# A change to a kernel

A Trainium2 kernel in raw Bass. Each change is traced through the code before it is run; then its result is given, and at the end why.

## The inputs

From the reference program:

~~~python
D_MODEL = 1024
BATCH = 1
SEQ = 512
DEPTH = 2
HEAD_DIM = 128
RET_HEADS = D_MODEL // (2 * HEAD_DIM)
RET_DK = HEAD_DIM
RET_DV = HEAD_DIM
HGRN_HEADS = D_MODEL // (2 * HEAD_DIM)
HGRN_DK = HEAD_DIM
HGRN_DV = HEAD_DIM
RET_WIDTH = RET_HEADS * RET_DV
HGRN_WIDTH = HGRN_HEADS * HGRN_DV
MIX_WIDTH = RET_WIDTH + HGRN_WIDTH
RET_QK_W = RET_HEADS * RET_DK
HGRN_QK_W = HGRN_HEADS * HGRN_DK
SPLIT_SIZES = (RET_QK_W, RET_QK_W, RET_WIDTH, RET_WIDTH,
               HGRN_QK_W, HGRN_QK_W, HGRN_WIDTH, HGRN_WIDTH)
IN_COLS = sum(SPLIT_SIZES)
D_FF = 2816
CONV_WIDTH = 3
CHUNK = 64
ROPE_BASE = 10000.0
EPS = 1e-6
N_MOD = 6
PLE_DIM = 256
HEAD_DIM_2 = 64
N_Q_HEADS = 16
N_KV_HEADS = 4
Q_PER_KV = N_Q_HEADS // N_KV_HEADS
WINDOW = 128
BLOCK = 128
ROPE_THETA = 10000.0
ATT_Q = N_Q_HEADS * HEAD_DIM_2
ATT_KV = N_KV_HEADS * HEAD_DIM_2
RW_HEADS = 16
RW_HEAD = 64
RW_DIM = RW_HEADS * RW_HEAD
DECAY_RANK = 64
ICLR_RANK = 64
GATE_RANK = 160
FFN_DIM = 2816
CONV_W = 3
def setup_inputs(seed=0):
    out = dict(first_inputs(seed))
    for name, value in second_inputs(seed + 1).items():
        if name != "x":
            out[name + "_2"] = value
    return out
def setup_inputs(seed=0):
    import zlib
    import numpy as np
    out = dict(_drawn_inputs(seed))
    spreads = {}
    factors = {'ret_norm_w': 6.259,
     'hgrn_norm_w': 5.295,
     'hgrn_lb_logits': 8.0,
     'norm2_w': 2.92,
     'conv_b': 8.0,
     'att_sinks_2': 4.739,
     'rw_gn_b_2': 4.947,
     'conv_b_2': 4.929}
    for name, (base, spread) in spreads.items():
        noise = np.random.default_rng([zlib.crc32(name.encode()), seed]).standard_normal(out[name].shape)
        drawn = base * np.exp(spread * noise) if base else spread * noise
        out[name] = __import__('jax').numpy.asarray(drawn.astype(out[name].dtype))
    for name, factor in factors.items():
        out[name] = (out[name] * factor).astype(out[name].dtype)
    return out
~~~

## The kernel

This version passes the check below. Parts that the changes do not touch are left out, as marked.

~~~python
from contextlib import ExitStack
import numpy as np
import concourse.bass as bass
from concourse import mybir
F32 = mybir.dt.float32
F32R = mybir.dt.float32r
I32 = mybir.dt.int32
ALU = mybir.AluOpType
ACT = mybir.ActivationFunctionType
AX = mybir.AxisListType
P = 128
D = 1024
S = 512
KD = D // P
DEPTH = 2
EPS = 1e-6
GN_EPS = 64e-5
FF = 2816
KF = FF // P
class Steps:
    def __init__(self, eng, own):
        self.eng, self.own, self.count, self.last = eng, own, 0, None
    def do(self, ins, signal=None):
        if signal is None:
            self.count += 1
            signal = (self.own, self.count)
        ins.then_inc(signal[0], 1)
        self.last = signal
        return signal
    def settle(self):
        if self.last is not None:
            self.eng.wait_ge(*self.last)
class Stage:
    def __init__(self, run, ctx, tag):
        self.run, self.nc, self.ctx, self.tag, self.sems = run, run.nc, ctx, tag, []
        self.index = len(run.stages)
        run.stages.append(self)
        if self.index >= 2:
            for s in run.stages[self.index - 2].sems:
                run.nc.release_semaphore(s)
    def sb(self, name, shape, dt=F32):
        return self.ctx.enter_context(self.nc.sbuf_tensor(f"{self.tag}_{name}", shape, dt))
# ... lines 43 to 62 left out
class Ring:
    COLS, FLAGS = 4096, 8
    def __init__(self, sc):
        self.hi, self.lo = sc.sb("w_hi", [P, self.COLS], F32R), sc.sb("w_lo", [P, self.COLS], F32R)
        self.hi_in = [sc.sem(f"w_hi_in{i}") for i in range(self.FLAGS)]
        self.lo_in = [sc.sem(f"w_lo_in{i}") for i in range(self.FLAGS)]
        self.neg_made, self.used = sc.sem("w_neg_made"), sc.sem("w_used")
        self.pieces, self.at, self.negated = [], 0, 0
    def append(self, src, width, flush):
        size = 512 if width <= 512 else 1024
        self.at = -(-self.at // size) * size
        end = self.at + size - self.COLS
        before = sum(p[2] < end for p in self.pieces)
        self.pieces.append((src, width, self.at, before, flush))
        self.at += size
    def span(self, n):
        at, width = self.pieces[n][2] % self.COLS, self.pieces[n][1]
        return slice(at, at + width)
    def landed(self, n):
        return 16 * (n // self.FLAGS + 1)
    def load_high(self, pool, n):
        src, _, _, before, _ = self.pieces[n]
        if before:
            pool.wait_ge(self.used, before)
        pool.dma_start(self.hi[:, self.span(n)], src).then_inc(self.hi_in[n % self.FLAGS], 16)
    def add_raw(self, pool, n):
        pool.wait_ge(self.neg_made, n + 1)
        pool.dma_start(self.lo[:, self.span(n)], self.pieces[n][0], accum_op=ALU.add)\
            .then_inc(self.lo_in[n % self.FLAGS], 16)
# ... lines 92 to 98 stand in the diff
        while added < len(self.pieces):
            self.add_raw(pool, added)
            added += 1
    def negate(self, st, upto):
        while self.negated <= min(upto, len(self.pieces) - 1):
            n = self.negated
            self.negated += 1
            s = self.span(n)
            st.eng.wait_ge(self.hi_in[n % self.FLAGS], self.landed(n))
            st.do(st.eng.activation(self.lo[:, s], self.hi[:, s].bitcast(F32), ACT.Copy, scale=-1.0),
                  (self.neg_made, n + 1))
def halved(units, count):
    out = [(i, src[:, 512 * h:512 * h + 512], 512, False) for h in range(2) for i, (src, _) in enumerate(units[:count])]
    out += [(i + count, src, width, i == 0) for i, (src, width) in enumerate(units[count:])]
    return out
def whole_units(units):
    return [(i, src, width, False) for i, (src, width) in enumerate(units)]
class Weights:
    def __init__(self, ring, stream):
        self.ring, self.hi, self.lo, self.base = ring, ring.hi, ring.lo, len(ring.pieces)
        self.widths, self.last = [], {}
        for i, (unit, src, width, flush) in enumerate(stream):
            ring.append(src, width, flush)
            self.widths.append(width)
            self.last[unit] = self.base + i + 1
        self.count = len(stream)
        self.taken = 0
        start = ring.pieces[self.base][2]
        own = [p[2] - start for p in ring.pieces[self.base:]]
        self.early, self.head = sum(at < 3072 for at in own), sum(at < 4096 for at in own)
    def done(self, units):
        return self.ring.used, self.last[units - 1]
    def high(self, st, unit):
        self.ring.negate(st, self.last[min(unit + 1, max(self.last))] - 1)
# ... lines 133 to 139 left out
    def blocks(self, pe, out, hh, hl, k0=0, first=True, last=True, ready=None):
        s, ks = self.take(pe), self.widths[self.taken - 1] // P
        for k in range(ks):
            a = slice(s + k * P, s + (k + 1) * P)
            if ready is not None:
                ready(k0 + k)
            pe.matmul(out, self.hi[:, a], hh[:, k0 + k, :], start=first and k == 0, stop=False)
            pe.matmul(out, self.hi[:, a], hl[:, k0 + k, :], start=False, stop=False)
            mm = pe.matmul(out, self.lo[:, a], hh[:, k0 + k, :], start=False, stop=last and k == ks - 1)
            if k == ks - 1:
                mm.then_inc(self.ring.used, 1)
            yield k
    def project(self, pe, out, hh, hl, k0=0, first=True, last=True, between=None, ready=None):
        for k in self.blocks(pe, out, hh, hl, k0, first, last, ready):
            if between is not None:
                between(k)
    def project_tokens(self, pe, outs, hh, hl, u, cols, hi_ready=None, lo_ready=None, after=None):
        s = self.take(pe)
        nk = D // cols
        for j in range(nk):
            k, b = u * nk + j, slice(s + j * cols, s + (j + 1) * cols)
            if hi_ready is not None:
                hi_ready(k)
            for t, out in enumerate(outs):
                a = slice(t * P, (t + 1) * P)
                pe.matmul(out, hh[:, k, a], self.hi[:, b], start=k == 0, stop=False)
                pe.matmul(out, hh[:, k, a], self.lo[:, b], start=False, stop=False)
            if lo_ready is not None:
                lo_ready(k)
            for t, out in enumerate(outs):
                a = slice(t * P, (t + 1) * P)
                mm = pe.matmul(out, hl[:, k, a], self.hi[:, b], start=False, stop=k == KD - 1)
            if j == nk - 1:
                mm.then_inc(self.ring.used, 1)
            if after is not None:
                after(k)
    def project_group(self, pe, outs, hh, hl, edge):
        for h in range(2):
            at = [self.take(pe) for _ in outs]
            for j in range(4):
                k = 4 * h + j
                edge.wait(pe, "hi", k + 1)
                for s, out in zip(at, outs):
                    a = slice(s + j * P, s + (j + 1) * P)
                    pe.matmul(out, self.hi[:, a], hh[:, k, :], start=k == 0, stop=False)
                    pe.matmul(out, self.lo[:, a], hh[:, k, :], start=False, stop=False)
                edge.wait(pe, "lo", k + 1)
                for s, out in zip(at, outs):
                    a = slice(s + j * P, s + (j + 1) * P)
                    mm = pe.matmul(out, self.hi[:, a], hl[:, k, :], start=False, stop=k == KD - 1)
                    if j == 3:
                        mm.then_inc(self.ring.used, 1)
class Edge:
    SUMS = {"sq": 8, "acc": 7, "sum": 1, "r": 1}
    TWICE = {"sq": 16, "acc": 14, "sum": 2, "r": 2}
    KINDS = {"first": {**SUMS, "xn": 8, "hi": 8, "h": 8, "lo": 8},
             "plain": {**SUMS, "x": 8, "xn": 8, "hi": 8, "h": 8, "lo": 8},
             "final": {**TWICE, "x": 16, "hi": 8, "lo": 8},
             "post": {**TWICE, "x": 8, "hi": 8, "lo": 8},
             "bare": {**SUMS, "x": 8, "hi": 8, "lo": 8},
             "last": {**SUMS, "x": 8},
             "again": {"xn": 8, "hi": 8, "lo": 8}}
    def __init__(self, run, kind):
        self.run, self.sems, self.base = run, run.edge_sems, dict(run.edge_base)
        for name, n in self.KINDS[kind].items():
            run.edge_base[name] += n
# ... lines 206 to 209 left out
    def hi_ready(self, pe):
        return lambda k: self.wait(pe, "hi", k + 1)
    def lo_ready(self, pe):
        return lambda k: self.wait(pe, "lo", k + 1)
    def act_square(self, st, k, src, part=0):
        if k >= 2:
            self.wait(st.eng, "acc", 7 * part + k - 1)
        st.settle()
        st.do(st.eng.activation(self.run.w[:, k % 2, :], src, ACT.Square), self.sig("sq", 8 * part + k + 1))
    def dve_acc(self, st, k, part=0):
        acc, w = self.run.acc, self.run.w[:, k % 2, :]
        self.wait(st.eng, "sq", 8 * part + k + 1)
# ... lines 222 to 226 left out
        st.do(ins, self.sig("acc", 7 * part + k + 1))
    def pe_sum(self, pe, part=0):
        bank, ones = self.run.banks[6], self.run.ones
        self.wait(pe, "acc", 7 * part + 7)
        pe.matmul(bank[:, :], ones[:, :], self.run.acc[:, :], start=True, stop=False)
        self.wait(pe, "sq", 8 * part + 8)
        pe.matmul(bank[:, :], ones[:, :], self.run.w[:, 1, :], start=False, stop=True)\
            .then_inc(self.sems["sum"], 1)
    def act_rstd(self, st, part=0):
        run = self.run
        st.settle()
        st.do(st.eng.activation(run.spare[:, 0:1], run.eps[:, 0:1], ACT.Ln))
        self.wait(st.eng, "sum", part + 1)
# ... lines 240 to 242 left out
        st.do(st.eng.activation(run.rstd[:, :], run.rstd[:, :], ACT.Exp, scale=-0.5), self.sig("r", part + 1))
    def dve_norm(self, st):
        run = self.run
        self.wait(st.eng, "r", 1)
        for k in range(KD + 1):
# ... lines 248 to 251 left out
            if k:
                self.wait(st.eng, "h", k)
                st.do(st.eng.tensor_tensor(run.hl[:, k - 1, :], run.w[:, (k - 1) % 3, :],
                                           run.hh[:, k - 1, :].bitcast(F32), ALU.subtract), self.sig("lo", k))
    def act_affine(self, st, k, scale, shift):
        run = self.run
        w = run.w[:, k % 3, :]
        self.wait(st.eng, "xn", k + 1)
        st.do(st.eng.activation(run.hh[:, k, :], w, ACT.Identity, scale=scale[:, k:k + 1], bias=shift[:, k:k + 1]),
              self.sig("hi", k + 1))
        st.settle()
        st.do(st.eng.activation(w, w, ACT.Identity, scale=scale[:, k:k + 1], bias=shift[:, k:k + 1]),
              self.sig("h", k + 1))
    def dve_add(self, st, k, y, gain):
        run = self.run
# ... lines 267 to 271 left out
        st.do(st.eng.scalar_tensor_tensor(out=run.x[:, k, :], in0=y, scalar=gain[:, k:k + 1], in1=run.x[:, k, :],
                                          op0=ALU.mult, op1=ALU.add), self.sig("x", k + 1))
    def dve_final(self, st, k, gain):
        run = self.run
# ... lines 276 to 278 left out
        st.do(st.eng.scalar_tensor_tensor(out=run.x[:, k, :], in0=run.x[:, k, :], scalar=gain[:, k:k + 1],
                                          in1=run.rstd[:, :], op0=ALU.mult, op1=ALU.mult), self.sig("x", 8 + k + 1))
    def act_high(self, st, k, scale, after=0):
        run = self.run
        self.wait(st.eng, "x", after + k + 1)
        st.settle()
        st.do(st.eng.activation(run.hh[:, k, :], run.x[:, k, :], ACT.Identity,
                                scale=1.0 if scale is None else scale[:, k:k + 1]), self.sig("hi", k + 1))
    def dve_low(self, st, k, scale):
        run = self.run
        self.wait(st.eng, "hi", k + 1)
        st.settle()
        hh, x = run.hh[:, k, :].bitcast(F32), run.x[:, k, :]
        if scale is None:
            ins = st.eng.tensor_tensor(run.hl[:, k, :], x, hh, ALU.subtract)
        else:
            ins = st.eng.scalar_tensor_tensor(out=run.hl[:, k, :], in0=x, scalar=scale[:, k:k + 1], in1=hh,
                                              op0=ALU.mult, op1=ALU.subtract)
        st.do(ins, self.sig("lo", k + 1))
    def dve_again(self, st, scale):
        run = self.run
        for k in range(KD + 1):
            if k < KD:
                st.settle()
                st.do(st.eng.tensor_tensor(run.w[:, k % 3, :], run.x[:, k, :], run.rstd[:, :], ALU.mult),
                      self.sig("xn", k + 1))
            if k:
                self.wait(st.eng, "hi", k)
                st.settle()
                st.do(st.eng.scalar_tensor_tensor(out=run.hl[:, k - 1, :], in0=run.w[:, (k - 1) % 3, :],
                                                  scalar=scale[:, k - 1:k], in1=run.hh[:, k - 1, :].bitcast(F32),
                                                  op0=ALU.mult, op1=ALU.subtract), self.sig("lo", k))
    def act_again(self, st, scale):
        run = self.run
        for k in range(KD):
            self.wait(st.eng, "xn", k + 1)
            st.settle()
# ... lines 316 to 324 stand in the diff
        self.steps, self.groups = len(sources), len(sources) // 4
    def load(self, sp, d):
        if d >= self.SLOTS:
            sp.wait_ge(self.added, d - self.SLOTS + 1)
        sp.dma_start(self.raw[:, d % self.SLOTS, :, :], self.src[d]).then_inc(self.loaded[d % self.SLOTS], 16)
    def add(self, st, d):
        g, c = d // 4, self.run.c_act
        row = self.rows[:, g % 2, :]
        st.eng.wait_ge(self.loaded[d % self.SLOTS], 16 * (d // self.SLOTS + 1))
        if d % 4 == 0 and g >= 2:
            st.eng.wait_ge(self.used, g - 1)
        for j in range(2):
            k = 2 * (d % 4) + j
            w = self.raw[:, d % self.SLOTS, j, :]
            st.settle()
            if k == 0:
                ins = st.eng.tensor_scalar(row, w, c[:, 0:1], None, ALU.mult)
            else:
                ins = st.eng.scalar_tensor_tensor(out=row, in0=w, scalar=c[:, k:k + 1], in1=row, op0=ALU.mult,
                                                  op1=ALU.add)
            st.do(ins, (self.added, d + 1) if j else None)
    def product(self, pe, g):
        pe.wait_ge(self.added, 4 * g + 4)
        for j in range(4):
            mm = pe.matmul(self.run.banks[7][:, 4 * g + j:4 * g + j + 1], self.rows[:, g % 2, j * P:(j + 1) * P],
                           self.run.ones[:, 0:1], start=True, stop=True)
        mm.then_inc(self.used, 1)
A_COLS = {"norm1": 8, "norm2": 8, "ret_w": 4, "hgrn_w": 4, "lb0": 4, "lb1": 4, "lsel": 1, "ada_b": 48,
          "conv0": KF, "conv1": KF, "conv2": KF, "conv_b": KF}
RW = 1024
B_COLS = {"norm_mix_pre": 8, "mu_r": 8, "mu_k": 8, "mu_v": 8, "mu_wa": 1, "mu_g": 2, "w0": 8, "a0": 8, "k_k": 8,
          "k_a": 8, "r_k": 8, "gn_w": 8, "gn_b": 8, "norm_mix_post": 8, "norm_ffn_pre": 8, "conv0": 2 * KF,
          "conv1": 2 * KF, "conv2": 2 * KF, "conv_b": 2 * KF, "norm_ffn_post": 8, "norm_ple": 8}
def offsets(cols):
    at, out = 0, {}
    for name, n in cols.items():
        out[name] = (at, at + n)
        at += n
    return out, at
A_AT, A_N = offsets(A_COLS)
B_AT, B_N = offsets(B_COLS)
HEADS = 4
LEVELS = 7
def rope_tables(run, st, pos_i, ang, turns, wrap, col, ready, made):
    dve = st.eng
    two_pi = 2.0 * np.pi
    hi = np.float32(6.28125)
    mid = np.float32(np.round((two_pi - float(hi)) * 2.0 ** 20) / 2.0 ** 20)
    low = np.float32(two_pi - float(hi) - float(mid))
    magic = float(np.float32(1.5 * 2 ** 23))
    pi = float(np.float32(3.1415925))
    def op(ins):
# ... lines 377 to 384 left out
    for part in (hi, mid, low):
        op(dve.scalar_tensor_tensor(out=ang[:, :], in0=turns[:, :], scalar=-float(part), in1=ang[:, :],
# ... lines 387 to 389 left out
    op(dve.tensor_tensor(turns[:, :], turns[:, :], wrap[:, :], ALU.subtract))
    op(dve.tensor_scalar(turns[:, :], turns[:, :], pi, -pi, ALU.min, ALU.max))
    st.do(dve.tensor_scalar(ang[:, :], ang[:, :], pi, -pi, ALU.min, ALU.max), (ready, 1))
def prologue(run, io, edge, nxt):
    with ExitStack() as ctx:
        sc = Stage(run, ctx, "pro")
        ada = Ada(sc, run, [io["ada"][0, g, d] for g in range(4) for d in range(4)], slots=8)
# ... lines 397 to 405 left out
        def _(sp):
# ... lines 407 to 409 left out
            for d in range(8):
                ada.load(sp, d)
# ... lines 412 to 418 left out
            for d in range(8, 16):
                ada.load(sp, d)
# ... lines 421 to 440 left out
        def _(dve):
            st = Steps(dve, own_v)
            for i, value in enumerate((EPS, 10.0 * float(np.log(2.0)), GN_EPS, 0.5)):
# ... lines 444 to 453 left out
            for d in range(16):
                ada.add(st, d)
# ... lines 456 to 460 left out
            dve.wait_ge(ada.used, 4)
# ... lines 462 to 468 left out
        def _(pe):
            pe.wait_ge(run.const_in, run.CONSTS)
            for g in range(4):
                ada.product(pe, g)
# ... lines 473 to 479 left out
def mixer_a(run, io, l, ws, edge, after, nxt):
    with ExitStack() as ctx:
        sc = Stage(run, ctx, f"ma{l}")
        x, banks, mods, par = run.x, run.banks, run.mods, run.par_a[:, l, :]
# ... lines 484 to 486 left out
        ada = Ada(sc, run, [io["ada"][0, g, d] for g in range(4, 12) for d in range(4)]) if l == 0 else None
# ... lines 488 to 491 left out
        raw, sw = sc.sb("raw", [P, 2, S]), sc.sb("sw", [P, 2, S])
# ... lines 493 to 507 left out
        diff, qk = raw, sw
# ... lines 509 to 537 left out
        def _(sp):
# ... lines 539 to 544 left out
            for d in range(ada.steps if ada else 0):
                ada.load(sp, d)
            sc.leave(sp)
        @block.scalar
        def _(act):
# ... lines 550 to 617 left out
            for G in range(9):
                J = G - 1
                for u in range(3):
# ... lines 621 to 647 left out
                    elif G < 4:
# ... lines 649 to 651 left out
                        st.do(act.activation(raw[:, u, :], banks[i % 2][:, :], ACT.Copy), (p_free, i + 1))
                        st.settle()
                        act.dma_start(sw[0:64, u, :], raw[64:128, u, :]).then_inc(sw_in[u], 16)
                        act.dma_start(sw[64:128, u, :], raw[0:64, u, :]).then_inc(sw_in[u], 16)
# ... lines 656 to 681 left out
        def _(pe):
# ... lines 683 to 776 left out
            for G in range(8):
                for u in range(3):
# ... lines 779 to 784 left out
                    ws.project(pe, banks[i % 2][:, :], hh, hl, between=between)
                    for g in range(ada.groups if ada else 0):
                        if ada_at(4 * g + 3) == i:
                            ada.product(pe, g)
# ... lines 789 to 796 left out
            for rest in early:
                for _ in rest:
                    pass
            for n in range(2, KD):
                after.wait(pe, "x", n - 1)
                ws.project(pe, banks[n % 2][:, :], mh, ml)
# ... lines 803 to 805 left out
        def lower_bounds(st):
# ... lines 807 to 813 left out
            st.do(dve.tensor_tensor(lbw[:, 0, :], lbw[:, 0, :], lbt[:, :], ALU.subtract))
            st.settle()
            st.do(dve.tensor_tensor(lbw[:, 1, :], lbw[:, 1, :], lbt[:, :], ALU.subtract), (lbd_made, 1))
# ... lines 817 to 826 left out
            st.do(dve.tensor_tensor(lbt[:, :], lbt[:, :], lbw[:, 0, :], ALU.subtract))
# ... lines 828 to 842 left out
        def head_out(st, H, weight, i):
# ... lines 844 to 853 left out
            st.do(dve.tensor_tensor(ml[:, H, :], merged[:, :], mh[:, H, :].bitcast(F32), ALU.subtract),
# ... lines 855 to 861 left out
        def rotate(st, h, u):
# ... lines 863 to 865 left out
            st.do(dve.tensor_tensor(r, raw[:, u, :], cos[:, :], ALU.mult))
# ... lines 867 to 870 left out
        def forget(st, h, i):
# ... lines 872 to 877 left out
            st.do(dve.tensor_tensor(ln_a[:, :], ln_a[:, :], ln_b[:, :], ALU.subtract))
# ... lines 879 to 887 left out
        def sub(st, h, li):
# ... lines 889 to 893 left out
            st.do(dve.tensor_tensor(dl, end, left, ALU.subtract))
            st.settle()
            st.do(dve.tensor_tensor(dr, right, end, ALU.subtract), (d_made, g + 1))
# ... lines 897 to 935 left out
        def _(dve):
# ... lines 937 to 946 left out
            for G in range(9):
                J = G - 1
                for u in range(3):
                    i = 3 * G + u
                    for d in range(ada.steps if ada else 0):
                        if ada_at(d) == i:
                            ada.add(st, d)
# ... lines 954 to 992 left out
                        forget(st, G - 4, i)
                    else:
                        times_sigmoid(st, qin[(G - 4) % 2])
                        sub(st, G - 4, 1)
                        sub(st, G - 4, 2)
                        mul(st, G - 4, 1)
            if ada:
                dve.wait_ge(ada.used, ada.groups)
                st.settle()
                at = A_AT["ada_b"][0]
                st.do(dve.tensor_tensor(mods[:, 0, 16:48], banks[7][:, 0:32], par[:, at + 16:at + 48], ALU.add))
            for n in range(KD):
                dve.wait_ge(*ws.done(first_out + n + 1))
                st.settle()
                st.do(dve.scalar_tensor_tensor(out=x[:, n, :], in0=banks[n % 2][:, :], scalar=mods[:, l, 16 + n:17 + n],
                                               in1=x[:, n, :], op0=ALU.mult, op1=ALU.add), after.sig("x", n + 1))
                if n:
                    after.dve_acc(st, n - 1)
            st.settle()
            sc.leave(dve)
def units_fa(io, l):
    return halved([(io["a_wgv"][l, n], D) for n in range(2 * KF)] + down_units(io["a_wd"], l), 4)
def ffn_a(run, io, l, ws, edge, after, nxt):
    with ExitStack() as ctx:
# ... lines 1017 to 1024 stand in the diff
                                                sc.sem("v_free"))
        lo_made = sc.sem("y_lo_made")
        own_a, own_v = sc.sem("own_a"), sc.sem("own_v")
        block = run.block
# ... lines 1029 to 1035 stand in the diff
            if ada:
                for d in range(ada.steps):
                    ada.load(sp, d)
            sc.leave(sp)
        @block.scalar
        def _(act):
            st = Steps(act, own_a)
            edge.act_rstd(st)
            for k in range(KD):
                edge.act_affine(st, k, run.scale, mods[:, l, 24:32])
                if k == 1:
                    ws.first_pieces(st, 8)
            sc.enter(act)
            for j in range(KF + 1):
                if j < KF:
                    ws.high(st, 2 * j + 2)
                    act.wait_ge(*ws.done(2 * j + 1))
                    if j >= 2:
                        act.wait_ge(conv_made, j - 1)
                    st.settle()
                    st.do(act.activation(a_in[:, j % 2, 2:S + 2], banks[j % 2][:, :], ACT.Copy), (a_made, j + 1))
                if j >= 1:
                    act.wait_ge(conv_made, j)
                    st.settle()
                    st.do(act.activation(conv[:, (j - 1) % 2, :], conv[:, (j - 1) % 2, :], ACT.Silu,
                                         bias=col("conv_b", j - 1)), (silu_made, j))
            for n in range(KD):
                ws.high(st, 2 * KF + 3 * n + 3)
                if n == KD - 1:
                    nxt.first_pieces(st, nxt.early)
                after.wait(act, "x", n + 1)
                after.act_square(st, n, x[:, n, :])
            st.settle()
            sc.leave(act)
        @block.tensor
        def _(pe):
            ws.project_group(pe, [banks[b][:, :] for b in (0, 2, 1, 3)], hh, hl, edge)
            sc.enter(pe)
            for j in range(2, KF):
                pe.wait_ge(a_made, j - 1)
                ws.project(pe, banks[j % 2][:, :], hh, hl)
                pe.wait_ge(v_free, j - 1)
                ws.project(pe, banks[2 + j % 2][:, :], hh, hl)
                for g in range(ada.groups if ada else 0):
                    if ada_at(4 * g + 3) + 3 == j:
                        ada.product(pe, g)
# ... lines 1082 to 1090 stand in the diff
        @block.vector
        def _(dve):
            st = Steps(dve, own_v)
            st.do(dve.tensor_scalar(run.scale[:, :], mods[:, l, 32:40], 1.0, None, ALU.add))
            st.settle()
            st.do(dve.tensor_tensor(run.scale[:, :], run.scale[:, :], par[:, A_AT["norm2"][0]:A_AT["norm2"][1]], ALU.mult))
            edge.dve_norm(st)
            sc.enter(dve)
            st.settle()
            st.do(dve.memset(a_in[:, :, 0:2], 0.0))
            for j in range(KF + 1):
                if j < KF:
                    b = j % 2
                    dve.wait_ge(a_made, j + 1)
                    st.settle()
                    st.do(dve.tensor_scalar(conv[:, b, :], a_in[:, b, 0:S], col("conv0", j), None, ALU.mult))
                    st.settle()
                    st.do(dve.scalar_tensor_tensor(out=conv[:, b, :], in0=a_in[:, b, 1:S + 1], scalar=col("conv1", j),
                                                   in1=conv[:, b, :], op0=ALU.mult, op1=ALU.add))
                    st.settle()
                    st.do(dve.scalar_tensor_tensor(out=conv[:, b, :], in0=a_in[:, b, 2:S + 2], scalar=col("conv2", j),
                                                   in1=conv[:, b, :], op0=ALU.mult, op1=ALU.add), (conv_made, j + 1))
                if j >= 1:
                    i = j - 1
                    dve.wait_ge(silu_made, j)
                    dve.wait_ge(*ws.done(2 * j))
                    st.settle()
# ... lines 1118 to 1126 stand in the diff
                        ada.add(st, d)
            if ada:
                dve.wait_ge(ada.used, ada.groups)
                st.settle()
                at = A_AT["ada_b"][0]
                st.do(dve.tensor_tensor(mods[:, 1, :], banks[7][:, 0:48], run.par_a[:, 1, at:at + 48], ALU.add))
            for n in range(KD):
                dve.wait_ge(*ws.done(2 * KF + 3 * (n + 1)))
                st.settle()
                st.do(dve.scalar_tensor_tensor(out=x[:, n, :], in0=banks[4 + n % 2][:, :],
                                               scalar=mods[:, l, 40 + n:41 + n], in1=x[:, n, :],
                                               op0=ALU.mult, op1=ALU.add), after.sig("x", n + 1))
                if n:
                    after.dve_acc(st, n - 1)
            st.settle()
            sc.leave(dve)
def down_units(w, l):
    out = []
    for n in range(KD):
        for k0 in range(0, KF, KD):
            k1 = min(k0 + KD, KF)
            out.append((w[l, n][:, k0 * P:k1 * P], (k1 - k0) * P))
    return out
PAIRS = 8
# ... lines 1151 to 1153 left out
def sigmoid_steps(st, dst, src, signal, half, bias=0.0, free=None):
    act = st.eng
    st.settle()
    st.do(act.activation(dst, src, ACT.Tanh, scale=0.5, bias=bias), free)
    st.settle()
    st.do(act.activation(dst, dst, ACT.Identity, scale=0.5, bias=half), signal)
# ... lines 1160 to 1163 left out
def units_at(io, l):
# ... lines 1165 to 1170 left out
    return stream + [(4 + n, src, D, n == 0) for n, src in enumerate(rest)]
def attention_b(run, io, l, ws, edge, again, nxt, mixed):
    with ExitStack() as ctx:
        sc = Stage(run, ctx, f"at{l}")
        half = run.eps[:, 3:4]
        banks, par = run.banks, run.par_b[:, l, :]
# ... lines 1177 to 1179 left out
        raw, sw, rot = sc.sb("raw", [P, 2, S]), sc.sb("sw", [P, 2, S]), sc.sb("rot", [P, 2, S])
# ... lines 1181 to 1210 left out
        def _(act):
# ... lines 1212 to 1241 left out
            for n in range(20):
# ... lines 1243 to 1250 left out
                if n < 12:
# ... lines 1252 to 1255 left out
                    st.do(act.activation(raw[:, b, :], bank_of(i)[:, :], ACT.Copy), (p_free, i + 1))
                    st.settle()
                    for q in range(4):
                        act.dma_start(sw[32 * q:32 * q + 32, b, :], raw[32 * (q ^ 1):32 * (q ^ 1) + 32, b, :])\
# ... lines 1260 to 1279 left out
        def _(pe):
            def slot(t):
                if t < T:
# ... lines 1283 to 1288 left out
                    for g in range(2):
                        rows = slice(64 * g, 64 * g + 64)
                        for j in range(2):
                            ib = 2 * f + j
                            mm = pe.matmul(banks[2 + g][:, 256 * j:256 * (j + 1)], rot[rows, p % 2, ib * P:(ib + 1) * P],
                                           kpad[rows, kb, ib * P:(ib + 2) * P], start=True, stop=True)
# ... lines 1295 to 1323 left out
            for h in range(2):
                at = [ws.take(pe) for _ in range(3)]
                for j in range(4):
                    k = 4 * h + j
                    tile, cols = slice(j * P, (j + 1) * P), slice(at[2] + j * 256, at[2] + (j + 1) * 256)
                    edge.wait(pe, "hi", k + 1)
                    for u in range(2):
                        a = slice(at[u] + j * P, at[u] + (j + 1) * P)
                        pe.matmul(banks[u][:, :], ws.hi[:, a], hh[:, k, :], start=k == 0, stop=False)
                        pe.matmul(banks[u][:, :], ws.lo[:, a], hh[:, k, :], start=False, stop=False)
                    for t in range(4):
                        a = slice(t * P, (t + 1) * P)
                        pe.matmul(banks[2 + t][:, 0:256], hh[:, k, a], ws.hi[:, cols], start=k == 0, stop=False)
                        pe.matmul(banks[2 + t][:, 0:256], hh[:, k, a], ws.lo[:, cols], start=False, stop=False)
                    edge.wait(pe, "lo", k + 1)
                    for u in range(2):
                        a = slice(at[u] + j * P, at[u] + (j + 1) * P)
                        mm = pe.matmul(banks[u][:, :], ws.hi[:, a], hl[:, k, :], start=False, stop=k == KD - 1)
                        if j == 3:
                            mm.then_inc(ws.ring.used, 1)
                    for t in range(4):
                        a = slice(t * P, (t + 1) * P)
                        mm = pe.matmul(banks[2 + t][:, 0:256], hl[:, k, a], ws.hi[:, cols], start=False, stop=k == KD - 1)
                    if j == 3:
                        mm.then_inc(ws.ring.used, 1)
            edge.pe_sum(pe, 1)
            sc.enter(pe)
            for n in range(4, 20):
# ... lines 1352 to 1368 left out
                ws.project(pe, bank_of(i)[:, :], hh, hl, between=between)
            pe.wait_ge(ol_made, 8)
            pe.wait_ge(t_kept, 32)
            for m in range(8):
                if m >= 4:
                    pe.wait_ge(y_free, m - 3)
                ws.project(pe, banks[2 + m % 4][:, :], oh, ol)
# ... lines 1376 to 1379 left out
        def _(dve):
# ... lines 1381 to 1392 left out
            def stats(t):
# ... lines 1394 to 1407 left out
                st.do(dve.tensor_tensor(es[:, b, :], sink[:, 4 * p:4 * p + 4], mx[:, b, :], ALU.subtract))
                st.settle()
                st.do(dve.tensor_scalar(nmx[:, b, :], mx[:, b, :], -1.0, None, ALU.mult), (stat_made, t + 1))
            def slot(t):
# ... lines 1412 to 1415 left out
                if t >= 5 and t % 2 == 1:
# ... lines 1417 to 1419 left out
                    st.do(dve.tensor_tensor(ol[:, p, :], banks[6][:, :], oh[:, p, :].bitcast(F32), ALU.subtract),
# ... lines 1421 to 1429 left out
            def rotate(nr):
# ... lines 1431 to 1436 left out
                st.do(dve.tensor_tensor(r, raw[:, b, :], cos[:, :], ALU.mult))
# ... lines 1438 to 1467 left out
def rwkv_b(run, io, l, ws, again, nxt, y_all):
    with ExitStack() as ctx:
        sc = Stage(run, ctx, f"rw{l}")
        half = run.eps[:, 3:4]
        banks, par = run.banks, run.par_b[:, l, :]
# ... lines 1473 to 1546 left out
        def _(pe):
# ... lines 1548 to 1589 left out
            again.wait(pe, "lo", KD)
            for n in range(3):
                if n == 2:
                    sc.enter(pe)
                ws.project(pe, claim("low", n), hh, hl)
            ws.project(pe, claim("k", 0), hh, hl)
            for p in range(PAIRS + 1):
# ... lines 1597 to 1603 left out
                else:
# ... lines 1605 to 1611 left out
                    ws.project(pe, claim("r", p), hh, hl, between=lambda k: chain_on(1 + (k == 3)))
# ... lines 1613 to 1615 left out
                    ws.project(pe, claim("v", p), hh, hl, between=lambda k: chain_on(1 + (k in (2, 5))))
# ... lines 1617 to 1626 left out
                    for j, (lhs, rh) in enumerate(((a, at_[:, b2, :]), (at_[:, b2, :], a), (kt, at_[:, b2, :]),
# ... lines 1628 to 1636 left out
                    for j, src in enumerate((v, e0, e1)):
# ... lines 1638 to 1681 left out
        def _(act):
# ... lines 1683 to 1690 left out
            def post(p, part):
                if part == 0:
# ... lines 1693 to 1713 left out
            for p in range(PAIRS + 1):
# ... lines 1715 to 1766 left out
                if p < PAIRS:
                    for j, dst in enumerate((vt, bt, ktt)):
# ... lines 1769 to 1787 left out
        def _(dve):
            st = Steps(dve, own_v)
            def do(ins, signal=None):
                st.do(ins, signal)
                st.settle()
# ... lines 1793 to 1806 left out
            def shift(f, name, p, dst, mu):
                dve.wait_ge(*read(name, p))
                do(dve.tensor_tensor(dst, z[:, f % 2, 0:S], z[:, f % 2, 1:S + 1], ALU.subtract))
# ... lines 1810 to 1821 left out
            for p in range(PAIRS + 1):
# ... lines 1823 to 1828 left out
                else:
# ... lines 1830 to 1838 left out
                    do(dve.tensor_tensor(lw[:, :], cum[:, :], lw[:, :], ALU.subtract), (c_made, p + 1))
                    step(4)
                    dve.wait_ge(asig, p + 1)
                    do(dve.tensor_scalar(kp[:, :], a[:, :], 1.0, col("k_a", p), ALU.subtract, ALU.mult))
# ... lines 1843 to 1929 left out
def mix_b(run, io, l, ws, edge, nxt, mixed, y_all):
    with ExitStack() as ctx:
        sc = Stage(run, ctx, f"mx{l}")
        half = run.eps[:, 3:4]
        banks, par = run.banks, run.par_b[:, l, :]
        hh, hl = run.hh, run.hl
        yh, yl = sc.sb("y_hi", [P, KD, S], F32R), sc.sb("y_lo", [P, KD, S], F32R)
# ... lines 1937 to 1980 left out
        def _(pe):
            def gate(m):
                if m >= 2:
                    pe.wait_ge(g_free, m - 1)
                ws.project(pe, banks[4 + m % 2][:, :], hh, hl)
            gate(0)
            sc.enter(pe)
            for m in range(KD):
# ... lines 1989 to 1992 left out
                ready = (lambda k: pe.wait_ge(yl_made, k + 1)) if m == 0 else None
                ws.project(pe, banks[2 + m % 2][:, :], yh, yl, ready=ready)
            for m in range(KD):
                if m >= 2:
                    pe.wait_ge(z_made, m - 1)
                ready = (lambda k: pe.wait_ge(ml_made, k + 1)) if m == 0 else None
                ws.project(pe, banks[m % 2][:, :], mh, ml, ready=ready)
# ... lines 2000 to 2003 left out
        def _(dve):
            st = Steps(dve, own_v)
            sc.enter(dve)
            for k in range(KD):
                st.settle()
                st.do(dve.tensor_copy(yh[:, k, :], y_all[:, k, :]))
                st.settle()
                st.do(dve.tensor_tensor(yl[:, k, :], y_all[:, k, :], yh[:, k, :].bitcast(F32), ALU.subtract),
                      (yl_made, k + 1))
            for m in range(KD):
# ... lines 2014 to 2023 left out
                st.do(dve.tensor_tensor(ml[:, m, :], mixed[:, m, :], mh[:, m, :].bitcast(F32), ALU.subtract),
# ... lines 2025 to 2040 left out
def units_fb(io, l):
    return halved([(io["b_wup"][l, n], D) for n in range(2 * KF)] + down_units(io["b_wd"], l), 4)
def ffn_b(run, io, l, ws, edge, after, nxt):
    with ExitStack() as ctx:
        sc = Stage(run, ctx, f"fb{l}")
        banks, par = run.banks, run.par_b[:, l, :]
        hh, hl = run.hh, run.hl
        col = b_columns(par)
        yh, yl = sc.sb("y_hi", [P, KF, S], F32R), sc.sb("y_lo", [P, KF, S], F32R)
# ... lines 2050 to 2056 left out
        lo_made, z_made = sc.sem("y_lo_made"), sc.sem("z_made")
# ... lines 2058 to 2065 left out
        def _(act):
            st = Steps(act, own_a)
            sc.enter(act)
            for j in range(KF):
# ... lines 2070 to 2074 left out
            for m in range(KD):
                ws.high(st, 2 * KF + 3 * m + 3)
                if m == KD - 1:
                    nxt.first_pieces(st, nxt.early)
                act.wait_ge(*ws.done(2 * KF + 3 * (m + 1)))
# ... lines 2080 to 2083 left out
        def _(pe):
# ... lines 2085 to 2087 left out
            for n in range(4, 2 * KF):
                pe.wait_ge(a_free, n - 3)
                ws.project(pe, banks[n % 4][:, :], hh, hl)
            for m in range(KD):
                if m >= 2:
                    pe.wait_ge(z_made, m - 1)
                for part, k0 in enumerate(range(0, KF, KD)):
                    ready = (lambda k: pe.wait_ge(lo_made, k + 1)) if m == 0 else None
                    ws.project(pe, banks[4 + m % 2][:, :], yh, yl, k0=k0, first=part == 0, last=part == 2, ready=ready)
            pe.wait_ge(*ws.done(2 * KF + 3 * KD))
            sc.leave(pe)
        @block.vector
        def _(dve):
            st = Steps(dve, own_v)
            def do(ins, signal=None):
                st.do(ins, signal)
                st.settle()
# ... lines 2105 to 2107 left out
            def finish(j):
# ... lines 2109 to 2112 left out
                do(dve.tensor_copy(yh[:, j, :], y[:, j % 2, :]))
                do(dve.tensor_tensor(yl[:, j, :], y[:, j % 2, :], yh[:, j, :].bitcast(F32), ALU.subtract),
                   (lo_made, j + 1))
            for n in range(2 * KF):
# ... lines 2117 to 2126 left out
            finish(KF - 1)
# ... lines 2128 to 2139 left out
def units_pl(io, l):
    units = [(io["b_wple"][l, n], D) for n in range(2)] + [(io["b_p"][l].rearrange("p k s -> p (k s)"), D)]
    units += [(io["b_wpg"][l, n], D) for n in range(KD)]
    return [(i, src, width, i == 4) for i, (src, width) in enumerate(units)]
def ple_b(run, io, l, ws, edge, after, nxt):
    with ExitStack() as ctx:
        sc = Stage(run, ctx, f"pl{l}")
        x, banks, par = run.x, run.banks, run.par_b[:, l, :]
# ... lines 2148 to 2153 left out
        out_done = sc.sem("out_done") if nxt is None else None
# ... lines 2155 to 2160 left out
        def _(sp):
            sc.enter_and_clear(sp)
            if nxt is None:
# ... lines 2164 to 2210 left out
        def _(pe):
# ... lines 2212 to 2214 left out
            for m in range(KD):
# ... lines 2216 to 2219 left out
                for k in range(2):
                    a = slice(s + (2 * (m % 4) + k) * P, s + (2 * (m % 4) + k + 1) * P)
                    b = slice(p + k * S, p + (k + 1) * S)
                    pe.matmul(out, ws.hi[:, a], ws.hi[:, b], start=k == 0, stop=False)
                    pe.matmul(out, ws.hi[:, a], ws.lo[:, b], start=False, stop=False)
                    mm = pe.matmul(out, ws.lo[:, a], ws.hi[:, b], start=False, stop=k == 1)
                if m == 3:
                    mm.then_inc(ws.ring.used, 1)
                elif m == KD - 1:
                    mm.then_inc(ws.ring.used, 2)
# ... lines 2230 to 2232 left out
            for k in range(KD):
                edge.wait(pe, "lo", k + 1)
                for u, s in enumerate((a, b)):
                    t = slice(s + k * P, s + (k + 1) * P)
                    pe.matmul(banks[4 + u][:, :], ws.hi[:, t], hh[:, k, :], start=k == 0, stop=False)
                    pe.matmul(banks[4 + u][:, :], ws.hi[:, t], hl[:, k, :], start=False, stop=False)
                    mm = pe.matmul(banks[4 + u][:, :], ws.lo[:, t], hh[:, k, :], start=False, stop=k == KD - 1)
                    if k == KD - 1:
                        mm.then_inc(ws.ring.used, 1)
            sc.enter(pe)
            for m in range(2, KD):
                pe.wait_ge(g_free, m - 1)
                ws.project(pe, banks[4 + m % 2][:, :], hh, hl)
# ... lines 2246 to 2270 left out
        sc = Stage(run, ctx, "fn")
# ... lines 2272 to 2312 left out
class Run:
    CONSTS = 16 * (3 + 2 * DEPTH)
    def __init__(self, nc, ctx, block):
        self.nc, self.block, self.stages = nc, block, []
        def sb(name, shape, dt=F32):
            return ctx.enter_context(nc.sbuf_tensor(name, shape, dt))
        def sem(name):
            return ctx.enter_context(nc.semaphore(name))
        self.sb, self.sem = sb, sem
        self.banks = [ctx.enter_context(nc.psum_tensor(f"bank{i}", [P, 512], F32)) for i in range(8)]
        self.x = sb("x", [P, KD, S])
        self.hh, self.hl = sb("h_hi", [P, KD, S], F32R), sb("h_lo", [P, KD, S], F32R)
        self.w, self.acc, self.rstd = sb("w", [P, 3, S]), sb("acc", [P, S]), sb("rstd", [P, S])
        self.c_act = sb("c_act", [P, KD])
        self.mods, self.scale, self.final_w = sb("mods", [P, DEPTH, 48]), sb("scale", [P, KD]), sb("final_w", [P, KD])
        self.ones, self.eye = sb("ones", [P, P]), sb("eye", [P, P])
        self.eps, self.spare = sb("eps", [P, 4]), sb("spare", [P, 4])
        self.par_a, self.par_b = sb("par_a", [P, DEPTH, A_N]), sb("par_b", [P, DEPTH, B_N])
        self.b_cos, self.b_sin = sb("b_cos", [P, S]), sb("b_sin", [P, S])
        self.left, self.cleared, self.const_in = sem("left"), sem("cleared"), sem("const_in")
        self.edge_sems = {n: sem(f"edge_{n}_made") for n in ("x", "sq", "acc", "sum", "r", "xn", "hi", "h", "lo")}
        self.edge_base = {n: 0 for n in self.edge_sems}
def layer_b(run, io, l, ws, edges, nxt):
    with ExitStack() as ctx:
        mixed = ctx.enter_context(run.nc.sbuf_tensor(f"mixed{l}", [P, KD, S], F32))
        attention_b(run, io, l, ws["at", l], edges["at", l], edges["rw", l], ws["rw", l], mixed)
        y_all = ctx.enter_context(run.nc.sbuf_tensor(f"y_all{l}", [P, KD, S], F32))
# ... lines 2340 to 2343 left out
def program(nc, io):
    with ExitStack() as ctx:
        block = ctx.enter_context(nc.Block())
        run = Run(nc, ctx, block)
        ring = Ring(run)
        ws, edges = {}, {}
        for l in range(DEPTH):
            ws["ma", l] = Weights(ring, units_ma(io, l))
            ws["fa", l] = Weights(ring, units_fa(io, l))
            edges["ma", l] = Edge(run, "plain" if l else "first")
            edges["fa", l] = Edge(run, "plain")
        for l in range(DEPTH):
# ... lines 2356 to 2360 left out
            edges["end", l] = Edge(run, "post" if l + 1 < DEPTH else "last")
        prologue(run, io, edges["ma", 0], ws["ma", 0])
        for l in range(DEPTH):
            mixer_a(run, io, l, ws["ma", l], edges["ma", l], edges["fa", l], ws["fa", l])
            last = l + 1 == DEPTH
            ffn_a(run, io, l, ws["fa", l], edges["fa", l], edges["at", 0] if last else edges["ma", l + 1],
                  ws["at", 0] if last else ws["ma", l + 1])
# ... lines 2368 to 2405 left out
def arrays_a(inp):
# ... lines 2407 to 2413 left out
    ada = inp["ada_w"].reshape(DEPTH, 4, 2, P, 12, S).transpose(0, 4, 1, 3, 2, 5)
    ada_b = feature_cols(inp["ada_b"])
    gv = np.stack([tiles(inp["w_gate"]), tiles(inp["w_val"])], 2).reshape(DEPTH, 2 * KF, P, D)
# ... lines 2417 to 2424 left out
    out = {"x": np.ascontiguousarray(inp["x"][0].T.reshape(KD, P, S).transpose(1, 0, 2)), "c": feature_cols(inp["c"])[0],
           "ada": ada, "a_wv": wv, "a_wh": wh, "a_wo": tiles(inp["w_out"]),
# ... lines 2427 to 2436 left out
    io = {n[3:]: nc.dram_tensor(n, a.shape, mybir.dt.from_np(a.dtype), kind="ExternalInput").ap()
          for n, a in arrays.items()}
# ... lines 2439 to 2442 left out
def constants_b():
# ... lines 2444 to 2446 left out
    row = np.arange(P)
    freq = np.stack([inv[row % half], np.where(row % 64 < half, -1.0, 1.0)], 1).astype(f)
# ... lines 2449 to 2452 left out
    first = np.where(inside & (j >= P), 0.0, -1e30)
    band = np.concatenate([first, later, later], 1).astype(f)
# ... lines 2455 to 2461 left out
    bones = (row[:, None] // 64 == row[None, :] // 64).astype(f)
# ... lines 2463 to 2465 left out
def arrays_b(inp):
# ... lines 2467 to 2481 left out
    inter = [h * KF + j for j in range(KF) for h in range(2)]
# ... lines 2483 to 2487 left out
    for i, n in enumerate(("mu_r", "mu_k", "mu_v")):
# ... lines 2489 to 2512 left out
~~~

## The check

Each version is built for the chip and then run in the instruction-level simulator with its race detector on. The run must end, and the outputs must be finite and agree with the reference within bounds. A version can fail by a data race, a semaphore race, a deadlock, NaN or inf, wrong values, a read of memory that it has not written, or a refusal by the build. The simulator fills memory that was never written with NaN and refuses most reads of bytes that still belong to an earlier tile.

## Change 1, to the kernel above

~~~diff
--- before.py
+++ after.py
@@ -92,7 +92,7 @@
     def stream(self, pool):
         added = 0
         for n, piece in enumerate(self.pieces):
-            while added < (n if piece[4] else n - 2):
+            while added < (n if piece[4] else n - 1):
                 self.add_raw(pool, added)
                 added += 1
             self.load_high(pool, n)
@@ -316,9 +316,9 @@
             st.do(st.eng.activation(run.hh[:, k, :], run.w[:, k % 3, :], ACT.Identity, scale=scale[:, k:k + 1]),
                   self.sig("hi", k + 1))
 class Ada:
-    def __init__(self, sc, run, sources, slots=2):
+    def __init__(self, sc, run, sources, slots=2, raw=None):
         self.run, self.src, self.SLOTS = run, sources, slots
-        self.raw = sc.sb("ada_raw", [P, slots, 2, S])
+        self.raw = sc.sb("ada_raw", [P, slots, 2, S]) if raw is None else raw
         self.rows = sc.sb("ada_rows", [P, 2, S])
         self.loaded = [sc.sem(f"ada_loaded{i}") for i in range(slots)]
         self.added, self.used = sc.sem("ada_added"), sc.sem("ada_used")
@@ -1017,8 +1017,12 @@
         sc = Stage(run, ctx, f"fa{l}")
         x, banks, mods, par = run.x, run.banks, run.mods, run.par_a[:, l, :]
         hh, hl = run.hh, run.hl
-        yh, yl = sc.sb("y_hi", [P, KF, S], F32R), sc.sb("y_lo", [P, KF, S], F32R)
-        ada = Ada(sc, run, [io["ada"][1, g, d] for g in range(12) for d in range(4)], slots=1) if l == 0 else None
+        yh = [sc.sb("y_hi0", [P, 2 * KD, S], F32R), sc.sb("y_hi1", [P, KF - 2 * KD, S], F32R)]
+        yl0 = sc.sb("y_lo0", [P, 2 * KD, S], F32R)
+        with run.nc.sbuf_tensor(f"fa{l}_ada_raw", [P, 3, 2, S], F32) as raw:
+            pass
+        yl = [yl0, sc.sb("y_lo1", [P, KF - 2 * KD, S], F32R)]
+        ada = Ada(sc, run, [io["ada"][1, g, d] for g in range(12) for d in range(4)], 3, raw) if l == 0 else None
         a_in = sc.sb("a_in", [P, 2, S + 2])
         conv, y = sc.sb("conv", [P, 2, S]), run.w
         a_made, conv_made, silu_made, v_free = (sc.sem("a_made"), sc.sem("conv_made"), sc.sem("silu_made"),
@@ -1029,7 +1033,7 @@
         def col(name, i):
             return par[:, A_AT[name][0] + i:A_AT[name][0] + i + 1]
         def ada_at(d):
-            return 1 + d * 18 // 48
+            return d // 3
         @block.sync
         def _(sp):
             sc.enter_and_clear(sp)
@@ -1082,9 +1086,10 @@
             for n in range(KD):
                 if n >= 2:
                     after.wait(pe, "x", n - 1)
-                for part, k0 in enumerate(range(0, KF, KD)):
-                    ready = (lambda k: pe.wait_ge(lo_made, k + 1)) if n == 0 else None
-                    ws.project(pe, banks[4 + n % 2][:, :], yh, yl, k0=k0, first=part == 0, last=part == 2, ready=ready)
+                for part in range(3):
+                    ready = (lambda k: pe.wait_ge(lo_made, 2 * KD * (part // 2) + k + 1)) if n == 0 else None
+                    ws.project(pe, banks[4 + n % 2][:, :], yh[part // 2], yl[part // 2], k0=KD * (part % 2),
+                               first=part == 0, last=part == 2, ready=ready)
             pe.wait_ge(*ws.done(2 * KF + 3 * KD))
             sc.leave(pe)
             after.pe_sum(pe)
@@ -1118,9 +1123,10 @@
                     st.do(dve.tensor_tensor(y[:, i % 2, :], banks[2 + i % 2][:, :], conv[:, i % 2, :], ALU.mult),
                           (v_free, j))
                     st.settle()
-                    st.do(dve.tensor_copy(yh[:, i, :], y[:, i % 2, :]))
-                    st.settle()
-                    st.do(dve.tensor_tensor(yl[:, i, :], y[:, i % 2, :], yh[:, i, :].bitcast(F32), ALU.subtract),
+                    hi, lo = (t[i // (2 * KD)][:, i % (2 * KD), :] for t in (yh, yl))
+                    st.do(dve.tensor_copy(hi, y[:, i % 2, :]))
+                    st.settle()
+                    st.do(dve.tensor_tensor(lo, y[:, i % 2, :], hi.bitcast(F32), ALU.subtract),
                           (lo_made, j))
                 for d in range(ada.steps if ada else 0):
                     if ada_at(d) == j:
~~~

### Trace

1. The diff, hunk by hunk.
- `Ring.stream`: the unflushed threshold for `add_raw` goes from `n - 2` to `n - 1`; touches `neg_made`, `hi_in`, `lo_in`.
- `Ada.__init__`: an optional `raw` buffer replaces the allocated one.
- `ffn_a` allocation: `yh` and `yl` split into 16 and 6 blocks; `fa{l}_ada_raw` `[P, 3, 2, S]` is opened and closed before `y_lo1`; slots go from 1 to 3.
- `ada_at(d)`: `1 + d * 18 // 48` becomes `d // 3`; it places `ada.add` on the vector engine and `ada.product` on the tensor engine.
- Down projection: `k0` becomes local to each half, and the `lo_made` index gets `2 * KD * (part // 2)`.
- Vector write of the hi and lo parts: indices `i // 16` and `i % 16`.

2. Ring. Before `load_high(n)`, `add_raw` now runs for pieces up to `n - 2`. It waits `neg_made >= n - 1`. Can that wait starve the queue? Negating piece `n - 2` needs only `hi_in` of that piece, which was loaded two trips earlier. Negations run in piece order, and a consumer of piece `n` needs piece `n`'s own negation anyway, so `n - 2` must already be negated by then. For n = 5: pieces 0..3 are added, piece 4 is loaded but not added. No cycle comes out of the printed lines.

3. Shared buffer. `raw` is 3 * 2 * 512 * 4 = 12288 bytes per partition. `y_lo1` is 6 * 512 * 4 = 12288 bytes. If the allocator reuses the released range, they coincide. Who writes first? `ada.add` reads `raw` for d = 47 at j = 47 // 3 = 15. The first `y_lo1` write is i = 16, so j = 17, on the same vector engine, behind `st.settle()`. Each add waits for its `loaded` flag, so every load has landed by then. The order is closed by `st.eng.wait_ge(self.loaded[d % self.SLOTS], 16 * (d // self.SLOTS + 1))` together with the settle chain. Space shrinks by the 4096 bytes of the old one-slot buffer.

4. Slots. `load(d)` for d >= 3 waits `added >= d - 2`. For d = 3 this needs add 0, and for d = 47 it needs `added >= 45`. Semaphore values for slot 0 are 16, 32, ... per pass, matching `16 * (d // 3 + 1)`. Three `loaded` semaphores keep a single load in flight on each. This agrees.

5. Down projection indices. part 0: half 0, k0 = 0. part 1: half 0, k0 = 8. part 2: half 1, k0 = 0, widths 6 * 128. For part 2 `ready(k)` waits `16 + k + 1`, giving 17..22, which are the `lo_made` values of i = 16..21. The lambda captures `part`, but `project` consumes it inside the same trip, so the value is current. The vector writes at i = 16 go to block 0 of the second tensors, matching.

6. Ada schedule on the vector engine, layer 0. With `d // 3`: j = 0 takes d = 0, 1, 2; j = 1 takes 3, 4, 5; j = 2 takes 6, 7, 8. In `add`, `if d % 4 == 0 and g >= 2: st.eng.wait_ge(self.used, g - 1)`. For d = 8, g = 2, so the vector engine waits `used >= 1` during its own trip j = 2. When does the tensor engine supply that?

7. Product 0 is issued under `if ada_at(4 * g + 3) + 3 == j`. With g = 0: `ada_at(3)` = 1, so j = 4. `used` is raised only by `mm.then_inc(self.used, 1)` in `product`. The tensor engine's stream in trip 4 is `pe.wait_ge(a_made, 3)`, a projection, `pe.wait_ge(v_free, 3)`, a projection, then product 0. The instructions follow the queue, so product 0 lies behind the wait for `v_free >= 3`.

8. Who raises `v_free` to 3? The vector engine's `st.do(dve.tensor_tensor(y[:, i % 2, :], ...), (v_free, j))` at trip j = 3. At the stall in trip j = 2 its increments are those of j = 1 and j = 2, so `v_free` is 2. Trip 3 is behind the `used >= 1` wait in the vector program. The cycle is:
- vector trip 2, add 8 waits for product 0;
- product 0 waits for `v_free >= 3`;
- `v_free` 3 comes from vector trip 3, after add 8.

9. Could `used` already be nonzero? This `Ada` takes its own `ada_used` from `sc.sem`; what `enter_and_clear` clears on entry is not shown, since the helper's body is left out. The products shown in `ffn_a` are only those in the j loop, which starts at 2; trips 2 and 3 match no g, since the smallest match is 4. Nothing else printed raises it.

10. Does the count rule agree with the passing code? Old schedule: `ada_at(8)` = 1 + 144 // 48 = 4, and `ada_at(3)` = 1 + 54 // 48 = 2, so product 0 sits in trip 5, needing `v_free >= 4` and `a_made >= 4`. Vector trip 4 raises `v_free` to 4 before its adds, and the scalar engine reaches `a_made` 4 after `conv_made >= 2`. The old wait is met with nothing to spare. The new one moved the add from trip 4 to trip 2, but the product only from 5 to 4.

11. Later groups, briefly: d = 12 falls at j = 4 and needs product 1, at tensor trip `ada_at(7) + 3` = 5, which needs `v_free >= 4`, available. d = 16 at j = 5 needs product 2 in trip 6, needing 5, available. d = 20 falls at j = 6 and needs product 3 in trip `5 + 3` = 8, which needs `v_free >= 7`: again not available at trip 6. The tensor products end at trip 47 // 3 + 3 = 18, inside the loop. So the cycle at d = 8 comes first.

12. Weighing. The aliasing and the index split close. The cycle in steps 6 to 8 depends on no timing: every schedule of layer 0's `ffn_a` reaches add 8 with `used` at 0. The forecast is that vector and tensor engines wait on each other for ever, before any value can be compared.

Verdict before the run: it deadlocks (chance of passing: 3 in 100).

### Result

The version deadlocked.

~~~text
DeadlockException: Deadlock detected!
simulate(): machine quiescent with 5 timeline(s) still parked — deadlock:
  Core 0: PE waits for DVE, DVE waits for PE.
  Core 0: PE is stuck at I-4110 (EventSemaphore, just before kernel.py:146): fa0_v_free (Sem199) is 2 and must be >= 3. DVE I-5800 (TensorTensor, kernel.py:1123) would add 1, but comes 8 instructions after I-5786, where DVE is stuck; 19 more instructions would add to it.
  Core 0: DVE is stuck at I-5786 (EventSemaphore, just before kernel.py:341): fa0_ada_used (Sem195) is 0 and must be >= 1. PE I-4139 (Matmult, kernel.py:349) would add 1, but comes 28 instructions after I-4110, where PE is stuck; 11 more instructions would add to it.
  Core 0: PL is stuck at I-40679 (DMACopy, kernel.py:87): w_used (Sem129) is 53 and must be >= 54. PE I-4134 (Matmult, kernel.py:148) would add 1, but comes 24 instructions after I-4110, where PE is stuck; 496 more instructions would add to it.
  Core 0: ACT is stuck at I-3581 (EventSemaphore, just before kernel.py:1064): fa0_conv_made (Sem197) is 3 and must be >= 4. DVE I-5796 (TensorScalarPtr, kernel.py:1116) would add 1, but comes 6 instructions after I-5786, where DVE is stuck; 18 more instructions would add to it.
  Core 0: SP is stuck at I-3417 (DMACopy, kernel.py:329): fa0_ada_added (Sem194) is 8 and must be >= 9. DVE I-5789 (TensorScalarPtr, kernel.py:343) would add 1, but comes 2 instructions after I-5786, where DVE is stuck; 39 more instructions would add to it.
~~~

## Trying a fix

Steps 6 to 8 found this cycle: DVE at `kernel.py:341` needs `fa0_ada_used` at 1, while PE, stuck before product 0, needs `fa0_v_free` at 3 and sees 2. A product in trip t needs t - 1 <= `ada_at(4 * g + 8)`. An offset of 2 supplies that and keeps the `d // 3` schedule.

~~~diff
--- before.py
+++ after.py
@@ -1082,5 +1082,5 @@
                 ws.project(pe, banks[2 + j % 2][:, :], hh, hl)
                 for g in range(ada.groups if ada else 0):
-                    if ada_at(4 * g + 3) + 3 == j:
+                    if ada_at(4 * g + 3) + 2 == j:
                         ada.product(pe, g)
             for n in range(KD):
~~~

Product 0 moves to tensor trip 3, behind `v_free >= 2`, which vector trip 2 raises before add 8. For every group `ada_at(4 * g + 8)` exceeds `ada_at(4 * g + 3)` by at least 1, so the bound holds, sometimes exactly. All 12 products fall in trips 3 to 17. Each still waits for adds of two vector trips earlier, which need no later projection. The shared buffer and the ring threshold run further for the first time; both close on the printed lines. Chance of passing: 88 in 100.

The patched version passed the check.

The run confirms that product 0 no longer closes a wait cycle and that the outputs agree; it was not run on a chip. The patch cures the fault and keeps the whole change, `d // 3` included, and the two rows. It gives up one trip of slack between a group's last add and its product. The shared buffer and the ring threshold passed only together with the rest, so no run tested either alone. The try said that both close on the printed lines, which is too strong: the addresses are not printed, and the body of `first_pieces` is left out.

## Why change 1 failed

The rule is that a row of `ada_rows` may be refilled only after the product of group g - 2, so every wait ahead of that product must be met before the refill in the vector program. Before the change the wider spacing of `1 + d * 18 // 48` kept this; with `d // 3` and two rows the offset of 3 was not safe. The rule comes from the code and the message; the Trainium skill ("Debugging Trainium Hangs") names unsatisfiable semaphore waits as a cause of hangs. A chip would hang as well (not run).

The trace in hindsight. Steps 6 to 8 decided it. Step 11's second cycle recounts: d = 20 in trip 6 needs product 3 in tensor trip 8, hence `v_free` >= 7 against 6. The patched version removes it too: product 3 moves to trip 7 and needs `v_free` >= 6. Step 9 rested on the left-out body of `enter_and_clear`; the message settles it with `fa0_ada_used` at 0. Step 3's "If the allocator reuses the released range" stays a condition that no printed line settles.

To carry over. When a change moves the refills of a buffer, or the steps that release it, within loops of two engines, recompute for each buffer-reuse wait the trip of its releasing instruction, and check that every wait ahead of that release is met by the trip in which the producer stalls.
